# A change to a kernel

A Trainium2 kernel in Tile. Each change is traced through the code before it is run; then its result is given, and at the end why.

## The inputs

From the reference program:

~~~python
D_MODEL = 1024
BATCH = 1
SEQ = 512
DEPTH = 2
GRID_W = 64
CTX_LEN = 256
N_HEADS = 8
HEAD_DIM = 64
V_DIM = 2 * HEAD_DIM
QK_W = N_HEADS * 2 * HEAD_DIM
ATTN_W = N_HEADS * V_DIM
Q_BLOCK = 128
ROPE_BASE = 10000.0
ROPE_AXIS_DIM = HEAD_DIM // 2
SSM_W = D_MODEL // 2
SSM_GROUP = 16
SSM_GROUPS = SSM_W // SSM_GROUP
SSM_STATE = 64
N_GROUPS = 4
EXPERTS_PER_GROUP = 8
N_EXPERTS = N_GROUPS * EXPERTS_PER_GROUP
TOP_K = 2
EXPERT_HIDDEN = D_MODEL // 2
MOE_BLOCK = 128
KVU_W = QK_W + ATTN_W + SSM_W
IN_W = KVU_W + QK_W + 2 * D_MODEL
ALPHA = (2.0 * DEPTH) ** 0.25
BETA = (8.0 * DEPTH) ** -0.25
LN_EPS = 1e-5
MOD_INIT = 0.5
kernel_name = 'hybrid_diffattn_s5_hmoe_prefix_trunk'
~~~

The reference program's inputs, by name, type and shape:

~~~text
x: float32 [1, 512, 1024]
c: float32 [1, 1024]
ctx: float32 [1, 256, 1024]
c_ctx: float32 [1024]
w_mod: float32 [2, 1024, 6144]
b_mod: float32 [2, 6144]
w_in: float32 [2, 1024, 5632]
lam_q1: float32 [2, 64]
lam_k1: float32 [2, 64]
lam_q2: float32 [2, 64]
lam_k2: float32 [2, 64]
subln_g: float32 [2, 128]
ssm_a_re: float32 [2, 2, 32, 64]
ssm_a_im: float32 [2, 2, 32, 64]
ssm_log_dt: float32 [2, 2, 32]
ssm_b_re: float32 [2, 2, 32, 64, 16]
ssm_b_im: float32 [2, 2, 32, 64, 16]
ssm_c_re: float32 [2, 2, 32, 16, 64]
ssm_c_im: float32 [2, 2, 32, 16, 64]
ssm_d: float32 [2, 512]
w_glu: float32 [2, 512, 512]
b_glu: float32 [2, 512]
w_pa: float32 [2, 1024, 1024]
w_ps: float32 [2, 512, 1024]
w_o: float32 [2, 1024, 1024]
ln1_g: float32 [2, 1024]
ln1_b: float32 [2, 1024]
router_g_w: float32 [2, 1024, 4]
router_g_b: float32 [2, 4]
router_e_w: float32 [2, 1024, 32]
router_e_b: float32 [2, 32]
moe_w1: float32 [2, 32, 1024, 512]
moe_w3: float32 [2, 32, 1024, 512]
moe_w2: float32 [2, 32, 512, 1024]
ln2_g: float32 [2, 1024]
ln2_b: float32 [2, 1024]
~~~

## The kernel

This version passes the check below. Parts that the changes do not touch are left out, as marked.

~~~python
import math
from contextlib import ExitStack
import numpy as np
import concourse.bass as bass
from concourse import mybir
F32 = mybir.dt.float32
F32R = mybir.dt.float32r
I32 = mybir.dt.int32
AF = mybir.ActivationFunctionType
ALU = mybir.AluOpType
AX = mybir.AxisListType
PSUM = bass.MemoryType.PSUM
DRAM = bass.MemoryType.DRAM
P = 128
D = 1024
LAT = 512
CTX = 256
TOK = LAT + CTX
DEPTH = 2
NH = 8
G = 32
NST = 64
GC = 16
STEP = 8
NBLK = TOK // STEP
NCTXB = CTX // STEP
NE = 32
FF = 512
LN_EPS = 1e-5
SMALL = 64
# ... lines 31 to 40 left out
def _layout(inp):
# ... lines 42 to 54 left out
    kq = [pairs(wk), pairs(wq), wv.reshape(DEPTH, D, 4, 256)]
    cols.append(np.stack(kq, axis=3).reshape(DEPTH, D, 12, 256))
# ... lines 57 to 107 left out
    rope = np.stack([np.tile(np.cos(ang), (4, 1)), np.tile(np.sin(ang), (4, 1))], axis=1)
# ... lines 109 to 112 left out
class Tags:
    def __init__(self, pool, bufs):
        self.p, self.bufs = pool, bufs
    def tile(self, shape, dtype, name, tag, bufs=None):
        return self.p.tile(shape, dtype, name=name, tag=tag, bufs=bufs or self.bufs[tag])
class Trunk:
    def __init__(self, ctx, tc, a):
# ... lines 120 to 122 left out
        self.cp = ctx.enter_context(tc.tile_pool(name="cp", reuse_waits="tile", bufs=1))
        self.dp = ctx.enter_context(tc.tile_pool(name="dp", reuse_waits="tile", bufs=1, space=DRAM))
# ... lines 125 to 129 left out
        self.ident, self.tri, self.sel2, self.eye16 = k[:, 0:128], k[:, 128:256], k[:, 256:258], k[:, 272:288]
        self.mhalf = cp.tile([P, 1], F32, name="mhalf")
        nc.vector.memset(self.mhalf, -0.5)
        self.ones = cp.tile([P, P], F32, name="ones")
# ... lines 134 to 146 left out
    def pool(self, es, name, bufs=1, **kw):
        if "space" not in kw:
            kw["reuse_waits"] = "tile"
        return es.enter_context(self.tc.tile_pool(name=name, bufs=bufs, **kw))
    def fill(self, n=1):
        while n and self.fillers:
            try:
                next(self.fillers[0])
                n -= 1
            except StopIteration:
                self.fillers.pop(0)
    def split(self, hi, lo, src, eng=None):
        nc = self.nc
        nc.scalar.activation(hi, src, AF.Copy)
        (eng or nc.gpsimd).tensor_tensor(lo, src, hi.bitcast(F32), op=ALU.subtract)
# ... lines 162 to 177 left out
    def mod_init(self, l0_only=False):
# ... lines 179 to 182 left out
        nc.scalar.activation(th, cr, AF.Tanh, scale=0.5)
# ... lines 184 to 188 left out
        for l in range(DEPTH):
            self.modc.append(cp.tile([P, 16, 2], F32, name=f"modc{l}"))
# ... lines 191 to 194 left out
    def mod_chunk(self, l, n):
        nc, a = self.nc, self.a
        raws = []
        for h in range(2):
            raw = self.wr.tile([P, 4, 256], F32, name="raw", tag="raw")
# ... lines 200 to 224 left out
    def make_hx(self, l):
        nc, a, pp = self.nc, self.a, self.pp
        self.hh = self.hp.tile([P, 8, TOK], F32R, name="hh")
        self.hl = self.hp.tile([P, 8, TOK], F32R, name="hl")
        xs = []
        for t in range(6):
            x = self.xp.tile([P, D], F32, name=f"x{t}", tag=f"x{t}")
            if l == 0:
                src = a["ctx"][t * P:(t + 1) * P] if t < 2 else a["x"][(t - 2) * P:(t - 1) * P]
            else:
                src = self.d_x[1][t * P:(t + 1) * P]
# ... lines 236 to 249 left out
    def w_chunk(self, src, pool=None, tag="w{}"):
        nc = self.nc
        hi, lo = [], []
        n = 256
        for h in range(src.shape[1] // 1024):
            raw = self.wr.tile([P, 4, 256], F32, name="raw", tag="raw")
            nc.sync.dma_start(raw.rearrange("p k c -> p (k c)"), src[:, h * 1024:(h + 1) * 1024])
            wh = (pool or self.wp).tile([P, 4, 256], F32R, name="wh", tag=tag.format("h", h))
            wl = (pool or self.wp).tile([P, 4, 256], F32R, name="wl", tag=tag.format("l", h))
            self.split(wh, wl, raw)
            hi += [wh[:, k] for k in range(4)]
            lo += [wl[:, k] for k in range(4)]
        return hi, lo
    def mm3(self, ps, lhs, rhs, first, last):
        nc = self.nc
        (ah, al), (bh, bl) = lhs, rhs
        nc.tensor.matmul(ps, ah, bh, start=first, stop=False)
        nc.tensor.matmul(ps, ah, bl, start=False, stop=False)
        nc.tensor.matmul(ps, al, bh, start=False, stop=last)
    def proj_t(self, ps, w, lo, hi):
        for k in range(8):
            self.mm3(ps, (w[0][k], w[1][k]), (self.hh[:, k, lo:hi], self.hl[:, k, lo:hi]), k == 0, k == 7)
# ... lines 272 to 275 left out
    def ssm_params(self, l):
# ... lines 277 to 281 left out
        are, aim, dt = t32("are"), t32("aim"), t32("dt")
# ... lines 283 to 293 left out
        v.tensor_tensor(er, are, dt, op=ALU.mult)
# ... lines 295 to 297 left out
        v.tensor_scalar(n, n, ROUND, None, ALU.subtract)
# ... lines 299 to 316 left out
        v.tensor_tensor(t1, are, are, op=ALU.mult)
        v.tensor_tensor(t2, aim, aim, op=ALU.mult)
        v.tensor_tensor(den, t1, t2, op=ALU.add)
        v.reciprocal(den, den)
        am = t32("am")
        v.tensor_scalar(am, pr[:, 1], 1.0, None, ALU.subtract)
        v.tensor_tensor(t1, am, are, op=ALU.mult)
# ... lines 324 to 328 left out
        v.tensor_tensor(fi, t1, t2, op=ALU.subtract)
        v.tensor_tensor(fi, fi, den, op=ALU.mult)
        q = tp.tile([P, 4, G], F32, name="q")
        def cmul(orr, oi, xr, xi, yr, yi, tmp, eng=v):
            eng.tensor_tensor(orr, xr, yr, op=ALU.mult)
            eng.tensor_tensor(tmp, xi, yi, op=ALU.mult)
            eng.tensor_tensor(orr, orr, tmp, op=ALU.subtract)
# ... lines 336 to 348 left out
        for i, t in enumerate((pr, pi)):
# ... lines 350 to 355 left out
            self.p9.append(p9)
            self.pw.append(pw)
# ... lines 358 to 366 left out
    def ssm_in(self, ch, eng):
        nc, pp, st = self.nc, self.pp, self.st
        g0 = 4 * ch
        W = [st.tile([P, 4, 8, GC], F32, name=f"W{i}", tag=f"W{i}", bufs=2) for i in range(2)]
        tmp = st.tile([P, 4, 8, GC], F32, name="Wt", tag="Wt" + ("v" if eng is nc.vector else "p"))
# ... lines 372 to 376 left out
        for i in range(2):
            ps = pp.tile([P, 512], F32, name="Bps", tag="s")
            for g in range(4):
                nc.tensor.transpose(ps[:, g * P:(g + 1) * P], W[i][:, g].rearrange("p s c -> p (s c)"), self.ident)
            b = st.tile([P, 4, P], F32, name=f"B{i}", tag=f"B{i}", bufs=8)
            nc.scalar.copy(b.rearrange("p g n -> p (g n)"), ps)
            B.append(b)
        return B
    def ssm_v(self, ch, B):
        nc, pp = self.nc, self.pp
        g0 = 4 * ch
        V = self.V
        for gg in range(2):
# ... lines 390 to 395 left out
            nc.scalar.copy(V[0:64, :, gs], pv[0:64])
            nc.vector.tensor_copy(V[64:128, :, gs, 0:NCTXB], pv[64:128, :, :, NCTXB - 1::-1])
            nc.vector.tensor_copy(V[64:128, :, gs, NCTXB:NBLK], pv[64:128, :, :, NBLK - 1:NCTXB - 1:-1])
    def ssm_scan(self, eng):
        st, V = self.st, self.V
        for i in range(1, NBLK):
            t1 = self.sp.tile([P, 2, G], F32, name="sc1", tag="sc1", bufs=2)
            t2 = self.sp.tile([P, 2, G], F32, name="sc2", tag="sc2", bufs=2)
            prev = V[:, :, :, i - 1]
            eng.tensor_tensor(t1, prev, self.A8r, op=ALU.mult)
            eng.tensor_tensor(t2, prev[:, ::-1], self.A8i, op=ALU.mult)
            eng.tensor_tensor(t1, t1, V[:, :, :, i], op=ALU.add)
            eng.tensor_tensor(V[:, :, :, i], t1, t2, op=ALU.add)
    def ssm_kern(self, ch, eng):
        nc, pp, st = self.nc, self.pp, self.st
        g0 = 4 * ch
        T = [st.tile([P, 4, 9, GC], F32, name=f"T{i}", tag=f"T{i}", bufs=2) for i in range(2)]
        tmp = st.tile([P, 4, 9, GC], F32, name="Tt", tag="Tt" + ("v" if eng is nc.vector else "p"))
# ... lines 414 to 416 left out
        self.cmul(T[0], T[1], x[0], x[1], y[0], y[1], tmp, eng)
        Gt = [st.tile([P, 4, 8, GC], F32, name=f"G{i}", tag=f"G{i}", bufs=self.gbufs) for i in range(2)]
        nc.scalar.copy(Gt[0][0:64], T[0][0:64, :, 1:9])
        nc.scalar.copy(Gt[0][64:128], T[0][64:128, :, 0:8])
        nc.scalar.activation(Gt[1][0:64], T[1][0:64, :, 1:9], AF.Copy, scale=-1.0)
        nc.scalar.activation(Gt[1][64:128], T[1][64:128, :, 0:8], AF.Copy, scale=-1.0)
        E = self.E
        for i in range(2):
            nc.vector.tensor_copy(E[i][0:64, :, 7:15], T[i][0:64, :, 0:8])
            nc.vector.tensor_copy(E[i][64:128, :, 0:8], T[i][64:128, :, 1:9])
# ... lines 427 to 432 left out
        nc.scalar.copy(L, ps[:, 0:240])
# ... lines 434 to 440 left out
    def ssm_out(self, ch, Gt, M, Yj):
        nc, pp, st = self.nc, self.pp, self.st
        g0 = 4 * ch
        X = st.tile([P, 2, 4, NBLK], F32, name="X", tag="X", bufs=2)
        V = self.V
        gs = slice(g0, g0 + 4)
        nc.gpsimd.memset(X[0:64, :, :, 0:1], 0.0)
        nc.gpsimd.memset(X[64:128, :, :, NCTXB - 1:NCTXB], 0.0)
        nc.scalar.copy(X[0:64, :, :, 1:NBLK], V[0:64, :, gs, 0:NBLK - 1])
        nc.vector.tensor_copy(X[64:128, :, :, 0:NCTXB - 1], V[64:128, :, gs, NCTXB - 2::-1])
        nc.vector.tensor_copy(X[64:128, :, :, NCTXB:NBLK], V[64:128, :, gs, NBLK - 2:NCTXB - 2:-1])
        ps = pp.tile([P, 512], F32, name="Yps", tag="s")
        for g in range(4):
            o = ps[0:NBLK, g * P:(g + 1) * P]
            nc.tensor.matmul(o, X[:, 0, g], Gt[0][:, g].rearrange("p s c -> p (s c)"), start=True, stop=False)
            nc.tensor.matmul(o, X[:, 1, g], Gt[1][:, g].rearrange("p s c -> p (s c)"), start=False, stop=False)
# ... lines 457 to 459 left out
    def gelu(self, y, t):
        nc = self.nc
        nc.scalar.activation(t, y, AF.Square)
        nc.gpsimd.tensor_scalar(t, t, 0.044715, 1.0, ALU.mult, ALU.add)
        nc.vector.tensor_tensor(t, t, y, op=ALU.mult)
        nc.scalar.activation(t, t, AF.Tanh, scale=GELU_C)
        nc.gpsimd.tensor_scalar(t, t, 0.5, 0.5, ALU.mult, ALU.add)
        nc.vector.tensor_tensor(y, y, t, op=ALU.mult)
    def u_proj(self, l):
        nc, pp = self.nc, self.pp
        for n in range(2):
            w = self.w_chunk(self.a["w_in"][l, n])
            for t in range(6):
                u = self.st.tile([P, 256], F32, name="u", tag="u", bufs=2)
                ps = pp.tile([P, 512], F32, name="ups", tag="pj")
                self.proj_r(ps[:, 0:256], w, t)
                nc.scalar.copy(u, ps[:, 0:256])
                nc.sync.dma_start(self.d_u[t * P:(t + 1) * P, n * 256:(n + 1) * 256], u)
    def u_turn(self, ch):
# ... lines 479 to 484 left out
        for g in range(4):
            nc.tensor.transpose(ps[:, g * NBLK:(g + 1) * NBLK], ug[:, g].rearrange("p s c -> p (s c)"), self.ident[0:NBLK, 0:NBLK])
        nc.vector.tensor_copy(self.U[:, 4 * ch:4 * ch + 4].rearrange("p g j -> p (g j)"), ps[:, 0:4 * NBLK])
    def mixers(self, l, own):
        nc, a, tc, pool = self.nc, self.a, self.tc, self.pool
        lo = self.segs(l)[0][0]
        with ExitStack() as es:
            self.pp = Tags(pool(es, "pp1", space=PSUM), {"pj": 3, "s": 3, "T": 1, "O": 1})
            self.mtags = "T", "O"
            self.gp = pool(es, "gp")
            with ExitStack() as e1:
                self.sp = pool(e1, "ssm_p")
                with ExitStack() as et:
                    self.spt = pool(et, "ssm_pt", side="right")
# ... lines 499 to 504 left out
                with ExitStack() as e2:
                    self.st = pool(e2, "ssm_t", side="right")
                    engs = [nc.gpsimd if ch in (2, 5, 7) else nc.vector for ch in range(8)]
                    B = [self.ssm_in(ch, engs[ch]) for ch in range(3)]
                    with ExitStack() as ex:
                        self.xp = pool(ex, "xp", side="right")
                        if own:
                            self.mod_init()
                            for n in range(8):
                                self.mod_chunk(l, n)
                        self.make_hx(l)
                    self.U = eu.tile([P, G, NBLK], F32, name="U")
                    self.V = pool(e1, "ssm_v").tile([P, 2, G, NBLK], F32, name="V")
                    self.u_proj(l)
                    self.fillers = [self.both(self.gates(l), self.mod_chunks(l, 8, 24 if own else 8))]
                    for ch in range(3, 8):
                        B.append(self.ssm_in(ch, engs[ch]))
                    self.fill(1)
                    for ch in range(8):
                        self.u_turn(ch)
                        self.ssm_v(ch, B[ch])
                        self.fill(ch % 2)
                self.st = st = pool(e1, "ssm_o", side="right")
                self.gbufs = 3
                self.E = [st.tile([P, 4, 15, GC], F32, name=f"E{i}") for i in range(2)]
                for t in self.E:
                    nc.gpsimd.memset(t, 0.0)
                K = [self.ssm_kern(ch, nc.gpsimd) for ch in range(2)]
                self.ssm_scan(nc.vector)
                K.append(self.ssm_kern(2, nc.gpsimd))
                self.fill(7)
                for ct in range(4):
                    Yj = st.tile([NBLK, 8, P], F32, name="Yj", tag="Yj")
                    for h in range(2):
                        ch = 2 * ct + h
                        if ch + 3 < 8:
                            K.append(self.ssm_kern(ch + 3, nc.gpsimd if ch == 2 else nc.vector))
                        self.ssm_out(ch, *K[ch], Yj[:, :, 64 * h:64 * h + 64])
                        self.fill(1)
                    y = st.tile([P, NBLK, 8], F32, name="y", tag="y")
                    for sh in range(2):
                        ps = self.pp.tile([P, 512], F32, name="ytp", tag="s")
                        for s in range(4):
                            nc.tensor.transpose(ps[:, s * NBLK:(s + 1) * NBLK], Yj[:, 4 * sh + s], self.ident[0:NBLK, 0:NBLK])
                        nc.scalar.copy(y[:, :, 4 * sh:4 * sh + 4].rearrange("p j s -> p s j"), ps[:, 0:4 * NBLK].rearrange("p (s j) -> p s j", s=4))
                    y = y.rearrange("p j s -> p (j s)")[:, lo:]
                    t = st.tile([P, TOK], F32, name="yt", tag="yt")
                    self.gelu(y, t[:, lo:])
                    nc.sync.dma_start(self.d_y[ct][:, lo:], y)
            self.glu(l)
    @staticmethod
    def both(a, b):
        for _ in a:
            next(b, None)
            yield
        yield from b
    def gates(self, l):
        nc, a = self.nc, self.a
        lo = self.segs(l)[0][0]
        for q, n4 in ((q, n4) for q in (1, 0) for n4 in range(4)):
            for n in range(2):
                w = self.w_pair(a["w_in"][l, 2 + 4 * q + n4][:, n * 1024:(n + 1) * 1024])
                g = self.gp.tile([P, TOK], F32, name="gt", tag="gt", bufs=1)
                for s0, s1 in self.segs(l):
                    ps = self.pp.tile([P, 512], F32, name="gps", tag="pj")
                    self.proj_t(ps[:, 0:s1 - s0], w, s0, s1)
                    nc.scalar.activation(g[:, s0:s1], ps[:, 0:s1 - s0], AF.Tanh, scale=0.5)
                nc.gpsimd.tensor_scalar(g[:, lo:], g[:, lo:], 0.5, 0.5, ALU.mult, ALU.add)
                nc.sync.dma_start(self.d_gate[q, 2 * n4 + n][:, lo:], g[:, lo:])
                yield
    def lam(self, l, lam_init):
        nc, ap = self.nc, self.ap
        r = ap.tile([P, 4, 64], F32, name="lamr")
        nc.scalar.dma_start(r.rearrange("p i d -> p (i d)"), self.a["lam"][l].rearrange("i d -> (i d)")[None, :].to_broadcast([P, 256]))
        e = ap.tile([P, 2], F32, name="lame")
        pr = ap.tile([P, 2, 64], F32, name="lamp")
        rr = r.rearrange("p (i t) d -> p i t d", t=2)
        nc.vector.tensor_tensor(pr, rr[:, :, 0], rr[:, :, 1], op=ALU.mult)
        nc.vector.tensor_reduce(e, pr, axis=AX.X, op=ALU.add)
        self.exp(ap, e)
# ... lines 585 to 737 stand in the diff
        t = pool.tile([P, D], F32, name=name, tag=tag or name)
        self.nc.sync.dma_start(t, src.to_broadcast([P, D]))
        return t
    def modrow(self, pool, l, v, sec, name, tag=None):
        return self.row(pool, name, self.d_mod[l][v:v + 1, sec * D:(sec + 1) * D], tag)
    def w_pair(self, src):
        nc = self.nc
        raw = self.wr.tile([P, 8, P], F32, name="raw", tag="raw")
        nc.sync.dma_start(raw.rearrange("p k c -> p (k c)"), src)
        wh = self.wp.tile([P, 8, P], F32R, name="wh", tag="wh")
        wl = self.wp.tile([P, 8, P], F32R, name="wl", tag="wl")
        self.split(wh, wl, raw)
        return [wh[:, k] for k in range(8)], [wl[:, k] for k in range(8)]
    def glu(self, l):
        nc, pp, a = self.nc, self.pp, self.a
        with ExitStack() as es:
            gq = self.pool(es, "gq")
            lo = self.segs(l)[0][0]
            b = gq.tile([P, 4], F32, name="bglu")
            nc.scalar.dma_start(b, a["b_glu"][l])
            nc.vector.tensor_scalar(b, b, 0.5, None, ALU.mult)
            gh, gl, sh, sl = (gq.tile([P, 4, TOK], F32R, name=n) for n in ("gh", "gl", "sh", "sl"))
            gs = []
            for ct in range(4):
                y = gq.tile([P, TOK], F32, name="gy", tag="gy", bufs=4)
                nc.sync.dma_start(y[:, lo:], self.d_y[ct][:, lo:])
                self.split(gh[:, ct, lo:], gl[:, ct, lo:], y[:, lo:], nc.vector)
                gs.append(y)
            for n2 in range(2):
                w = self.w_pair(a["w_glu"][l, n2])
                for n in range(2):
                    nn = 2 * n2 + n
                    t = gq.tile([P, TOK], F32, name="gs_", tag="gt_", bufs=2)
                    for s0, s1 in self.segs(l):
                        ps = pp.tile([P, 512], F32, name="glps", tag="pj")
                        for k in range(4):
                            self.mm3(ps[:, 0:s1 - s0], (w[0][4 * n + k], w[1][4 * n + k]), (gh[:, k, s0:s1], gl[:, k, s0:s1]), k == 0, k == 3)
                        nc.scalar.activation(t[:, s0:s1], ps[:, 0:s1 - s0], AF.Tanh, bias=b[:, nn:nn + 1], scale=0.5)
                    nc.gpsimd.tensor_scalar(t[:, lo:], t[:, lo:], 0.5, 0.5, ALU.mult, ALU.add)
                    nc.vector.tensor_tensor(t[:, lo:], t[:, lo:], gs[nn][:, lo:], op=ALU.mult)
                    self.split(sh[:, nn, lo:], sl[:, nn, lo:], t[:, lo:], nc.vector)
            for n in range(8):
                if n % 2 == 0:
                    w = self.w_pair(a["w_ps"][l, n // 2])
                    self.fill(1)
                g = gq.tile([P, TOK], F32, name="gs", tag="gs", bufs=2)
                nc.sync.dma_start(g[:, lo:], self.d_gate[1, n][:, lo:])
                for s0, s1 in self.segs(l):
                    ps = pp.tile([P, 512], F32, name="psps", tag="pj")
                    o = 4 * (n % 2)
                    for k in range(4):
                        self.mm3(ps[:, 0:s1 - s0], (w[0][o + k], w[1][o + k]), (sh[:, k, s0:s1], sl[:, k, s0:s1]), k == 0, k == 3)
                    nc.vector.tensor_tensor(g[:, s0:s1], g[:, s0:s1], ps[:, 0:s1 - s0], op=ALU.mult)
                nc.sync.dma_start(self.d_ms[n][:, lo:], g[:, lo:])
    def branches(self, l):
        nc, pp, a = self.nc, self.pp, self.a
        lo = self.segs(l)[0][0]
        with ExitStack() as es:
            bq = self.pool(es, "bq")
            ath, atl = self.ath, self.atl
            for n in range(8):
                w = self.w_pair(a["w_pa"][l, n])
                ga = bq.tile([P, TOK], F32, name="ga", tag="ga", bufs=2)
                ms = bq.tile([P, TOK], F32, name="ms", tag="ms", bufs=2)
                nc.sync.dma_start(ga[:, lo:], self.d_gate[0, n][:, lo:])
                nc.sync.dma_start(ms[:, lo:], self.d_ms[n][:, lo:])
                for s0, s1 in self.segs(l):
                    pa = pp.tile([P, 512], F32, name="paps", tag="pj")
                    for k in range(8):
                        self.mm3(pa[:, 0:s1 - s0], (w[0][k], w[1][k]), (ath[:, k, s0:s1], atl[:, k, s0:s1]), k == 0, k == 7)
                    nc.vector.tensor_tensor(ga[:, s0:s1], ga[:, s0:s1], pa[:, 0:s1 - s0], op=ALU.mult)
                nc.vector.tensor_tensor(ga[:, lo:], ga[:, lo:], ms[:, lo:], op=ALU.add)
                self.split(self.mh[:, n, lo:], self.ml[:, n, lo:], ga[:, lo:], nc.vector)
    def norm(self, pool, z, out):
        nc = self.nc
        st = pool.tile([P, 2, 6], F32, name="bst", tag="bst", bufs=2)
        for h in range(2):
# ... lines 815 to 821 left out
        nc.scalar.activation(out, z, AF.Identity, bias=r[:, 1:2], scale=r[:, 0:1])
    def out_proj(self, l, g1, w):
        nc, pp, a, op = self.nc, self.pp, self.a, self.op
        tiles = list(range(6) if l == 0 else range(2, 6))
        w = w + [self.w_chunk(a["w_o"][l, c], op, f"wo{c}" + "{}{}") for c in (2, 3)]
        z = {}
        def load(t):
            z[t] = op.tile([P, D], F32, name="z", tag="z", bufs=2)
            if l == 0:
                src = a["ctx"][t * P:(t + 1) * P] if t < 2 else a["x"][(t - 2) * P:(t - 1) * P]
            else:
                src = self.d_x[1][t * P:(t + 1) * P]
            nc.sync.dma_start(z[t], src)
# ... lines 835 to 843 left out
        for v in ((1, 0) if l == 0 else (0,)):
            gs[v] = self.modrow(op, l, v, 4, f"sc{v}")
# ... lines 846 to 853 left out
        def chunk(c, t):
            ps = pp.tile([P, 512], F32, name="ops", tag="pj")
            for k in range(8):
                self.mm3(ps[:, 0:256], (self.mh[:, k, t * P:(t + 1) * P], self.ml[:, k, t * P:(t + 1) * P]), (w[c][0][k], w[c][1][k]), k == 0, k == 7)
# ... lines 858 to 861 left out
        def finish(t):
# ... lines 863 to 873 left out
            lp = pp.tile([P, 512], F32, name="lps", tag="O")
            for k0 in (0, 4):
                T = pp.tile([P, 512], F32, name="hT", tag="T")
                for k in range(4):
                    nc.tensor.transpose(T[:, k * P:(k + 1) * P], h[:, (k0 + k) * P:(k0 + k + 1) * P], self.ident)
                hT = op.tile([P, 4, P], F32, name="hTs", tag="hTs", bufs=2)
                nc.scalar.copy(hT.rearrange("p k t -> p (k t)"), T)
                for k in range(4):
                    nc.tensor.matmul(lp[:, 0:36], hT[:, k], rw[:, k0 + k], start=k0 + k == 0, stop=k0 + k == 7)
# ... lines 883 to 886 left out
        for i, t in enumerate(tiles):
# ... lines 888 to 895 left out
    def merge(self, l, ea):
        with ExitStack() as es:
            self.pp = Tags(self.pool(es, "pp3", space=PSUM), {"pj": 4, "T": 2, "O": 2})
            wo = self.pool(es, "wo")
            mm = self.pool(es, "mm")
            self.mh = mm.tile([P, 8, TOK], F32R, name="mh")
            self.ml = mm.tile([P, 8, TOK], F32R, name="ml")
            self.branches(l)
            w = [self.w_chunk(self.a["w_o"][l, c], wo, f"wo{c}" + "{}{}") for c in range(2)]
            g1 = {v: self.modrow(wo, l, v, 2, f"g1{v}") for v in ((1, 0) if l == 0 else (0,))}
            ea.close()
            self.op = self.pool(es, "op", side="right")
            self.out_proj(l, g1, w)
    def dense(self, l, lam_init, alone=False):
        own = l == 0 or alone
        with ExitStack() as es, ExitStack() as ea, ExitStack() as eh:
            self.wr = self.pool(es, "wr", 2)
            self.wp = self.pool(es, "wp", 3)
            self.mp = self.pool(es, "mp", 1)
            self.hp = self.pool(eh, "hp", side="right")
            self.mixers(l, own)
            if l == 0:
                self.fillers.append(self.mod_chunks(1, 0, 24))
            self.attention(l, lam_init, eh, ea)
            self.merge(l, ea)
    def route(self, l):
        nc, pp, rp, rt = self.nc, self.pp, self.rp, self.rt
# ... lines 923 to 926 left out
        def tl(shape, name, pool=None, dt=F32):
            return (pool or rt).tile([P] + list(shape), dt, name=name)
        def first_max(vals, n, name, pool=None):
            m = tl([nt], name + "m", pool)
            v.tensor_reduce(m, vals, axis=AX.X, op=ALU.max)
# ... lines 932 to 935 left out
            v.tensor_reduce(mi, c, axis=AX.X, op=ALU.min)
# ... lines 937 to 941 left out
        es = tl([nt, 8], "es")
        v.tensor_reduce(es, t4.rearrange("p t g e -> p t e g"), axis=AX.X, op=ALU.add)
        m1, O1 = first_max(es, 8, "r1")
        es2 = tl([nt, 8], "es2")
        v.scalar_tensor_tensor(es2, O1, -3.0e38, es, ALU.mult, ALU.add)
        m2, O2 = first_max(es2, 8, "r2")
        E = []
        for i, O in enumerate((O1, O2)):
            e = tl([nt, 4, 8], f"E{i}")
            v.tensor_tensor(e, bc(G_[:, :, :, None], [P, nt, 4, 8]), bc(O[:, :, None, :], [P, nt, 4, 8]), op=ALU.mult)
            E.append(e.rearrange("p t g e -> p t (g e)"))
# ... lines 953 to 961 left out
        nc.tensor.matmul(pos[:, 0:n_], self.ones, Mc[:, 0:nt].rearrange("p t e -> p (t e)"), start=False, stop=True)
        cps = pp.tile([P, 512], F32, name="cps", tag="hs1")
        nc.tensor.matmul(cps[:, 0:NE], self.ones, Mc[:, nt], start=True, stop=True)
# ... lines 965 to 973 left out
        for i in range(2):
            v.tensor_tensor_scan(inc[:, i], bc(self.ones[:, 0:1], [P, NE]), R[:, 2 * i], 0.0, ALU.mult, ALU.add)
            v.tensor_tensor(R[:, 2 * i + 1], inc[:, i], R[:, 2 * i], op=ALU.subtract)
# ... lines 977 to 979 left out
        v.scalar_tensor_tensor(d, R[:, 1], float(P), base, ALU.mult, ALU.subtract)
# ... lines 981 to 985 left out
        for i in range(2):
            v.tensor_tensor(M, E[i], pb, op=ALU.mult)
            v.tensor_reduce(sl[:, i], M, axis=AX.X, op=ALU.add)
        hi, lo, tid = tl([2, nt], "hi"), tl([2, nt], "lo"), tl([nt], "tid")
        v.tensor_scalar(hi, sl, 0.5, 1.0 / P, ALU.add, ALU.mult)
        v.tensor_scalar(hi, hi, 0.5, ROUND, ALU.subtract, ALU.add)
        v.tensor_scalar(hi, hi, ROUND, None, ALU.subtract)
        v.scalar_tensor_tensor(lo, hi, -float(P), sl, ALU.mult, ALU.add)
# ... lines 994 to 996 left out
        for i in range(2):
            for t in range(nt):
                ol = rt.tile([P, P], F32, name="ol", tag="ol", bufs=2)
                oh = rt.tile([P, 2, nch], F32, name="ohi", tag="ohi", bufs=2)
                v.tensor_scalar(ol, self.iota, lo[:, i, t:t + 1], None, ALU.is_equal)
                v.tensor_scalar(oh[:, 0], self.iota[:, 0:nch], hi[:, i, t:t + 1], tid[:, t:t + 1], ALU.is_equal, ALU.mult)
                v.tensor_scalar(oh[:, 1], self.iota[:, 0:nch], hi[:, i, t:t + 1], -float((2 - i) * nt * P), ALU.is_equal, ALU.mult)
                nc.tensor.matmul(ip[:, 0:2 * nch], ol, oh.rearrange("p i n -> p (i n)"), start=i + t == 0, stop=i == 1 and t == nt - 1)
        self.idx = rp.tile([P, nch], I32, name="idx")
        self.odx = rp.tile([P, nch], I32, name="odx")
        fx = rt.tile([P, nch], F32, name="fx")
# ... lines 1008 to 1013 left out
        col = rt.tile([NE, 8], F32, name="col")
# ... lines 1015 to 1019 left out
        tab = rt.tile([NE, NE + 2 * nbig], F32, name="tab")
# ... lines 1021 to 1029 left out
        nc.tensor.matmul(tp[0:1, 0:NE + 2 * nbig], self.ones[0:NE, 0:1], tab, start=True, stop=True)
# ... lines 1031 to 1039 left out
        v.tensor_tensor(ge.rearrange("p (t g) -> p t g", g=4), lg[:, :, 0:4], bc(gm[:, :, None], [P, nt, 4]), op=ALU.subtract)
# ... lines 1041 to 1050 left out
    def experts(self, l):
        nc, tc, pp, a = self.nc, self.tc, self.pp, self.a
# ... lines 1053 to 1056 left out
        S = SMALL
        def load(i, hi, engines=None):
            kw = {} if engines is None else {"engines": engines}
            return nc.values_load(self.regs[0:1, i:i + 1], min_val=0, max_val=hi, skip_runtime_bounds_check_because=why, **kw)
        ns, nb, nm, npair = load(o, NE), load(o + 1, nbig), load(o + 2, NE), load(o + 3, nbig)
# ... lines 1062 to 1069 left out
        def weights(e, names):
            for n in names:
                k = 4 if n == "2" else 8
                src = a["moe_w" + n][l, bass.ds(e, 1)].rearrange("o (k p) f -> p (o k) f", p=P)
# ... lines 1074 to 1096 left out
        def turn_small(i):
            if i < NE:
                x, ident = xsmall(i)
# ... lines 1100 to 1111 left out
        class Small:
# ... lines 1113 to 1128 left out
            def turn(me):
                turn_small(me.i + 1)
                gather_small(me.i + 2)
# ... lines 1132 to 1147 left out
        class Big:
# ... lines 1149 to 1160 left out
            def turn(me):
                turn_big(me.i + 1)
                gather_big(me.i + 2)
# ... lines 1164 to 1181 left out
        def switch(i):
            if i < nbig:
                first = load(NE + nbig + i, 1)
                with tc.If(first > 0):
                    e = load(NE + i, NE - 1, [ET.SP])
                    for n in "132":
                        k = 4 if n == "2" else 8
                        src = a["moe_w" + n][l, bass.ds(e, 1)].rearrange("o (k p) f -> p (o k) f", p=P)
# ... lines 1190 to 1244 left out
        tiles = list(range(6)) if l == 0 else list(range(2, 6))
# ... lines 1246 to 1264 left out
    def moe(self, l, out):
        tc = self.tc
        with ExitStack() as es:
            self.rp = es.enter_context(tc.tile_pool(name="rp2", reuse_waits="tile", bufs=1))
            with ExitStack() as e2:
                self.pp = e2.enter_context(tc.tile_pool(name="ppm", reuse_waits="tile", bufs=1, space=PSUM))
                with tc.tile_pool(name="rt", reuse_waits="tile", bufs=1) as self.rt:
                    self.route(l)
                self.Ap = e2.enter_context(tc.tile_pool(name="Ap", bufs=1))
                self.wk = e2.enter_context(tc.tile_pool(name="wk", reuse_waits="tile", bufs=1))
# ... lines 1275 to 1278 left out
            with tc.tile_pool(name="cb", reuse_waits="tile", bufs=1) as self.cb:
                self.combine(l, out)
    def trunk(self, out):
        for l in range(DEPTH):
            lam_init = 0.8 - 0.6 * math.exp(-0.3 * l)
            with ExitStack() as es:
                tc = self.tc
                self.rp = es.enter_context(tc.tile_pool(name="rp", reuse_waits="tile", bufs=1))
# ... lines 1287 to 1305 left out
~~~

## The check

Each version is built for the chip and then run in the instruction-level simulator with its race detector on. The run must end, and the outputs must be finite and agree with the reference within bounds. A version can fail by a data race, a semaphore race, a deadlock, NaN or inf, wrong values, a read of memory that it has not written, or a refusal by the build. The simulator fills memory that was never written with NaN and refuses most reads of bytes that still belong to an earlier tile. Tile gives a tile its slot at its first write; tiles of one tag take their slots in the order in which the code first writes them, while other ready work may be reordered; a deadlock over slots is found when the kernel is built. The race detector takes semaphore waits and drains, with what follows from them, as order. Queue order serves between TensorE's matmuls and transposes, except in the row-tile case below; on another engine it does not order a compute instruction's write after an earlier compute instruction's read, whatever the distance. It also counts as data races, when nothing orders them, two engines on one PSUM bank and 32-partition quadrant, reads included; two matmuls from different row tiles of one tiling mode into one bank and quadrant; and two Pool instructions in which different Q7 cores both read or both write the same 16 partitions, the cores being counted from each operand's start partition. A wait on an engine's compute instruction covers its earlier compute instructions. Most reads of SBUF or PSUM bytes last written under another tensor's name are refused, padding included.

## Change 1, to the kernel above

~~~diff
--- before.py
+++ after.py
@@ -585,153 +585,224 @@
         self.lamc = ap.tile([P, 1], F32, name="lamc")
         nc.vector.tensor_tensor(self.lamc, e[:, 0:1], e[:, 1:2], op=ALU.subtract)
         nc.vector.tensor_scalar(self.lamc, self.lamc, lam_init, None, ALU.add)
-    def qk(self, l, j, which):
+    def w_load(self):
+        if self.wsrc:
+            raw = self.wr.tile([P, 1024], F32, name="raw", tag="raw")
+            self.nc.sync.dma_start(raw, self.wsrc.pop(0))
+            self.wraw.append(raw)
+    def w_split(self):
+        if self.wraw:
+            wh = self.wp.tile([P, 1024], F32R, name="wh", tag="wh")
+            wl = self.wp.tile([P, 1024], F32R, name="wl", tag="wl")
+            self.split(wh, wl, self.wraw.pop(0))
+            self.wready.append((wh, wl))
+            self.w_load()
+    def w_views(self, n):
+        wh, wl = self.wready.pop(0)
+        return [[t[:, i * n:(i + 1) * n] for i in range(1024 // n)] for t in (wh, wl)]
+    def group(self, l, j):
         nc, pp, bp = self.nc, self.pp, self.bp
-        q = which == "q"
-        src = self.a["w_in"][l, 10 + 3 * j + (1 if q else 0)]
-        sc = 0.125 if q else 1.0
-        lo = CTX if q and l == DEPTH - 1 else 0
-        hi = [bp.tile([P, TOK], F32R, name=f"fh{n}", tag=f"fh{n}", bufs=2) for n in range(2)]
-        lw = [bp.tile([P, TOK], F32R, name=f"fl{n}", tag=f"fl{n}", bufs=2) for n in range(2)]
         cos, sin = self.rope[:, 0], self.rope[:, 1]
-        f, t = ([bp.tile([P, LAT], F32, name=f"{m}{n}", tag=f"{m}{n}") for n in range(2)] for m in ("f", "rt"))
-        for n in range(2):
-            w = self.w_pair(src[:, n * 1024:(n + 1) * 1024])
-            p_ = pp.tile([P, 512], F32, name="qkps", tag="pj")
-            self.proj_t(p_, w, CTX, TOK)
-            nc.vector.scalar_tensor_tensor(f[n], p_, sc, cos, ALU.mult, ALU.mult)
-            nc.vector.scalar_tensor_tensor(t[1 - n], p_, sc, sin, ALU.mult, ALU.mult)
-            yield
-            if lo == 0:
-                p_ = pp.tile([P, 512], F32, name="qkpc", tag="pj")[:, 0:CTX]
-                self.proj_t(p_, w, 0, CTX)
-                nc.scalar.activation(hi[n][:, 0:CTX], p_, AF.Copy, scale=sc)
-                nc.vector.scalar_tensor_tensor(lw[n][:, 0:CTX], p_, sc, hi[n][:, 0:CTX].bitcast(F32), ALU.mult, ALU.subtract)
+        self.parts[j] = {}
+        for which in "kq":
+            sc = 0.125 if which == "q" else 1.0
+            lo = CTX if which == "q" and l == DEPTH - 1 else 0
+            hi = [bp.tile([P, TOK], F32R, name=f"fh{n}", tag=f"fh{n}", bufs=2) for n in range(2)]
+            lw = [bp.tile([P, TOK], F32R, name=f"fl{n}", tag=f"fl{n}", bufs=2) for n in range(2)]
+            f, t = ([bp.tile([P, LAT], F32, name=f"{m}{n}", tag=f"{m}{n}") for n in range(2)] for m in ("f", "rt"))
+            for n in range(2):
+                w = self.w_views(P)
+                p_ = pp.tile([P, 512], F32, name="qkps", tag="pj")
+                for k in range(8):
+                    self.mm3(p_, (w[0][k], w[1][k]), (self.hh[:, k, CTX:], self.hl[:, k, CTX:]), k == 0, k == 7)
+                    if k == 3:
+                        yield
+                self.w_split()
+                if which == "q" and n == 1:
+                    self.w_split()
                 yield
-        for n in range(2):
-            nc.gpsimd.tensor_tensor(f[n], f[n], t[n], op=ALU.subtract if n == 0 else ALU.add)
-            self.split(hi[n][:, CTX:], lw[n][:, CTX:], f[n], nc.vector if n else nc.gpsimd)
-        plan = [("Q", (hi[0], hi[1], lw[0], lw[1]))] if q else [("KH", hi + hi), ("KL", lw + lw)]
-        for h in range(2):
-            for name, src in plan:
-                t = bp.tile([P, 2, TOK], F32R, name=name, tag=name, bufs=2)
-                for m in range(2):
-                    i = 2 * h + m
-                    for b in range(4):
-                        nc.sync.dma_start(t[32 * b:32 * b + 32, m, lo:].bitcast(F32), src[b][32 * i:32 * i + 32, lo:].bitcast(F32))
-                self.heads[2 * j + h][name] = t
-    def vproj(self, l, j):
-        nc, pp, bp = self.nc, self.pp, self.bp
-        w = self.w_chunk(self.a["w_in"][l, 12 + 3 * j])
+                nc.vector.scalar_tensor_tensor(f[n], p_, sc, cos, ALU.mult, ALU.mult)
+                nc.vector.scalar_tensor_tensor(t[1 - n], p_, sc, sin, ALU.mult, ALU.mult)
+                if lo == 0:
+                    p_ = pp.tile([P, 512], F32, name="qkpc", tag="pj")[:, 0:CTX]
+                    self.proj_t(p_, w, 0, CTX)
+                    yield
+                    nc.scalar.activation(hi[n][:, 0:CTX], p_, AF.Copy, scale=sc)
+                    nc.vector.scalar_tensor_tensor(lw[n][:, 0:CTX], p_, sc, hi[n][:, 0:CTX].bitcast(F32), ALU.mult, ALU.subtract)
+            for n in range(2):
+                nc.gpsimd.tensor_tensor(f[n], f[n], t[n], op=ALU.subtract if n == 0 else ALU.add)
+                self.split(hi[n][:, CTX:], lw[n][:, CTX:], f[n], nc.vector if n else nc.gpsimd)
+            self.parts[j][which] = hi, lw
+        w = [a + b for a, b in zip(self.w_views(256), self.w_views(256))]
         v = [[bp.tile([P, 6, P], F32R, name=n, tag=n, bufs=3) for n in ("vh", "vl")] for h in range(2)]
+        self.parts[j]["v"] = v
         for t in range(6):
             ps = pp.tile([P, 512], F32, name="vps", tag="pj")
             self.proj_r(ps[:, 0:256], w, t)
+            if t == 1:
+                self.w_split()
+            yield
             for h in range(2):
                 self.split(v[h][0][:, t], v[h][1][:, t], ps[:, h * P:(h + 1) * P], nc.vector)
-            yield
-        for h in range(2):
-            self.heads[2 * j + h]["V"] = v[h]
-    def group(self, l, j):
-        yield from self.qk(l, j, "k")
-        yield from self.qk(l, j, "q")
-        yield from self.vproj(l, j)
-    def attend(self, h, t0, nk):
-        nc, pp, bp = self.nc, self.pp, self.bp
-        KH, KL, Q, (vh, vl) = (self.heads[h][n] for n in ("KH", "KL", "Q", "V"))
-        nkey = nk * P
-        ah = bp.tile([P, 6, 256], F32R, name="ah", tag="ah")
-        al = bp.tile([P, 6, 256], F32R, name="al", tag="al")
-        for s in range(2):
-            q0 = t0 + s * P
-            pm, rz = [], []
+    def stack(self, l, h):
+        nc, bp = self.nc, self.bp
+        (kh, kl), (qh, ql) = (self.parts[h // 2][n] for n in "kq")
+        lo = CTX if l == DEPTH - 1 else 0
+        out = []
+        for name, src, lo in (("KH", kh + kh, 0), ("KL", kl + kl, 0), ("Q", qh + ql, lo)):
+            t = bp.tile([P, 2, TOK], F32R, name=name, tag=name, bufs=2)
             for m in range(2):
-                S = pp.tile([P, 1024], F32, name="S", tag="S")
-                for c0 in range(0, nkey, 512):
-                    c1 = min(c0 + 512, nkey)
-                    nc.tensor.matmul(S[:, c0:c1], Q[:, m, q0:q0 + P], KH[:, m, c0:c1], start=True, stop=False)
-                    nc.tensor.matmul(S[:, c0:c1], Q[:, m, q0:q0 + P], KL[:, m, c0:c1], start=False, stop=True)
-                nm = bp.tile([P, 1], F32, name="nm", tag="nm", bufs=4)
-                nc.vector.tensor_reduce(nm, S[:, 0:nkey], axis=AX.X, op=ALU.max, negate=True)
-                p_ = bp.tile([P, TOK], F32, name=f"p{m}", tag=f"p{m}", bufs=2)
-                z = bp.tile([P, 1], F32, name="z", tag="z", bufs=4)
-                nc.scalar.activation(p_[:, 0:nkey], S[:, 0:nkey], AF.Exp, bias=nm, accum_out=z)
-                r = bp.tile([P, 1], F32, name="rz", tag="rz", bufs=4)
-                nc.vector.reciprocal(r, z)
-                pm.append(p_[:, 0:nkey])
-                rz.append(r)
-            nc.vector.tensor_tensor(rz[1], rz[1], self.lamc, op=ALU.mult)
-            nc.vector.tensor_scalar(pm[1], pm[1], rz[1], None, ALU.mult)
-            nc.vector.scalar_tensor_tensor(pm[0], pm[0], rz[0], pm[1], ALU.mult, ALU.subtract)
-            for k0 in range(0, nk, 4):
-                k1 = min(k0 + 4, nk)
-                T = pp.tile([P, 512], F32, name="T", tag="T" if k0 == 0 else "pj")
-                for k in range(k0, k1):
-                    nc.tensor.transpose(T[:, (k - k0) * P:(k - k0 + 1) * P], pm[0][:, k * P:(k + 1) * P], self.ident)
-                Tv = T[:, 0:(k1 - k0) * P].rearrange("p (k q) -> p k q", q=P)
-                self.split(ah[:, k0:k1, s * P:(s + 1) * P], al[:, k0:k1, s * P:(s + 1) * P], Tv, nc.vector)
-            yield
-        O = pp.tile([P, 512], F32, name="O", tag="O")
-        for k in range(nk):
-            self.mm3(O[:, 0:256], (vh[:, k], vl[:, k]), (ah[:, k], al[:, k]), k == 0, k == nk - 1)
-        o = bp.tile([P, 256], F32, name="o", tag="o")
-        sq = bp.tile([P, 256], F32, name="sq", tag="sq")
-        nc.scalar.copy(o, O[:, 0:256])
-        nc.scalar.activation(sq, O[:, 0:256], AF.Square)
+                i = 2 * (h % 2) + m
+                for b in range(4):
+                    nc.sync.dma_start(t[32 * b:32 * b + 32, m, lo:].bitcast(F32), src[b][32 * i:32 * i + 32, lo:].bitcast(F32))
+            out.append(t)
+        self.heads[h] = out
+    def attention(self, l, lam_init, eh, ea):
+        nc, a = self.nc, self.a
+        with ExitStack() as es:
+            pp = self.pp = Tags(self.pool(es, "pp2", space=PSUM), {"pj": 2, "S": 2, "T": 1, "O": 1})
+            self.mtags = "pj", "pj"
+            bp = self.bp = self.ap = self.pool(es, "bp")
+            self.rope = bp.tile([P, 2, LAT], F32, name="rope")
+            nc.sync.dma_start(self.rope, a["rope"])
+            self.lam(l, lam_init)
+            sub = bp.tile([P, 1], F32, name="sub")
+            nc.scalar.dma_start(sub, a["subln"][l])
+            nc.vector.tensor_scalar(sub, sub, 1.0 - lam_init, None, ALU.mult)
+            es.enter_context(self.tc.manual_schedule())
+            self.heads, self.parts = {}, {}
+            self.wsrc = [a["w_in"][l, 10 + 3 * j + c][:, n * 1024:(n + 1) * 1024] for j in range(4) for c in (0, 1, 2) for n in range(2)]
+            self.wraw, self.wready = [], []
+            self.w_load()
+            self.w_load()
+            self.w_split()
+            for _ in self.group(l, 0):
+                pass
+            self.stack(l, 0)
+            self.stack(l, 1)
+            units = []
+            for h in range(NH):
+                for t0, nk in ((CTX, 6), (CTX + 256, 6)) + (((0, 2),) if l < DEPTH - 1 else ()):
+                    pair = {"h": h, "t0": t0, "nk": nk}
+                    units += [(pair, 0), (pair, 1)]
+            per = len(units) // 4
+            more, quota = None, 0
+            prev = done = None
+            for u, (p, s) in enumerate(units + [(None, 0)] * 3):
+                j, i = divmod(u, per)
+                if i == 0:
+                    for _ in more or ():
+                        pass
+                    if j == 3:
+                        eh.close()
+                        at = self.pool(ea, "at", side="right")
+                        self.ath, self.atl = (at.tile([P, 8, TOK], F32R, name=n) for n in ("ath", "atl"))
+                    more = self.group(l, j + 1) if j < 3 else self.heads_back(l) if j == 3 else iter(())
+                steps = 2 if i < per // 2 else 1
+                if l and j < 3:
+                    steps = 2
+                cur = self.scores(p, s) if p else None
+                if done:
+                    self.values(done)
+                next(more, None)
+                if cur:
+                    self.soften(cur)
+                if done:
+                    self.norm1(done)
+                if prev:
+                    self.turn(prev, cur)
+                if steps > 1:
+                    next(more, None)
+                if j >= 3:
+                    self.fill(2)
+                if done:
+                    self.norm2(done, sub)
+                done = prev["pair"] if prev and prev["s"] == 1 else None
+                prev = cur
+                if p and s == 1 and p is units[(p["h"] + 1) * per // 2 - 1][0] and p["h"] + 2 < NH:
+                    while "q" not in self.parts[p["h"] // 2 + 1]:
+                        next(more)
+                    self.stack(l, p["h"] + 2)
+            while self.fillers:
+                self.fill(1)
+    def scores(self, p, s):
+        nc, bp = self.nc, self.bp
+        KH, KL, Q = self.heads[p["h"]]
+        q0, nkey = p["t0"] + s * P, p["nk"] * P
+        cur = {"pair": p, "s": s, "p": [], "z": [], "S": []}
+        for m in range(2):
+            S = self.pp.tile([P, 1024], F32, name="S", tag="S")
+            for c0 in range(0, nkey, 512):
+                c1 = min(c0 + 512, nkey)
+                nc.tensor.matmul(S[:, c0:c1], Q[:, m, q0:q0 + P], KH[:, m, c0:c1], start=True, stop=False)
+                nc.tensor.matmul(S[:, c0:c1], Q[:, m, q0:q0 + P], KL[:, m, c0:c1], start=False, stop=True)
+            nm = bp.tile([P, 1], F32, name="nm", tag="nm", bufs=4)
+            nc.vector.tensor_reduce(nm, S[:, 0:nkey], axis=AX.X, op=ALU.max, negate=True)
+            e = bp.tile([P, TOK], F32, name=f"p{m}", tag=f"p{m}", bufs=2 - m)
+            z = bp.tile([P, 1], F32, name="z", tag="z", bufs=4)
+            nc.scalar.activation(e[:, 0:nkey], S[:, 0:nkey], AF.Exp, bias=nm, accum_out=z)
+            cur["p"].append(e[:, 0:nkey])
+            cur["z"].append(z)
+            cur["S"].append(S)
+        return cur
+    def soften(self, cur):
+        nc, bp = self.nc, self.bp
+        (p0, p1), r = cur["p"], []
+        for m in range(2):
+            r.append(bp.tile([P, 1], F32, name="rz", tag="rz", bufs=4))
+            nc.vector.reciprocal(r[m], cur["z"][m])
+        nc.vector.tensor_tensor(r[1], r[1], self.lamc, op=ALU.mult)
+        nc.vector.tensor_scalar(p1, p1, r[1], None, ALU.mult)
+        nc.vector.scalar_tensor_tensor(p0, p0, r[0], p1, ALU.mult, ALU.subtract)
+    def turn(self, u, cur):
+        nc, bp, p, s = self.nc, self.bp, u["pair"], u["s"]
+        if s == 0:
+            p["ah"] = bp.tile([P, 6, 256], F32R, name="ah", tag="ah")
+            p["al"] = bp.tile([P, 6, 256], F32R, name="al", tag="al")
+        for k0 in range(0, p["nk"], 4):
+            k1 = min(k0 + 4, p["nk"])
+            if k0 == 0:
+                T = self.pp.tile([P, 512], F32, name="T", tag="T")
+            else:
+                T = u["S"][1][:, 768:1024] if cur is None else cur["S"][1][:, 768:1024]
+            for k in range(k0, k1):
+                nc.tensor.transpose(T[:, (k - k0) * P:(k - k0 + 1) * P], u["p"][0][:, k * P:(k + 1) * P], self.ident)
+            Tv = T[:, 0:(k1 - k0) * P].rearrange("p (k q) -> p k q", q=P)
+            self.split(p["ah"][:, k0:k1, s * P:(s + 1) * P], p["al"][:, k0:k1, s * P:(s + 1) * P], Tv, nc.vector)
+    def values(self, p):
+        nc, bp = self.nc, self.bp
+        vh, vl = self.parts[p["h"] // 2]["v"][p["h"] % 2]
+        O = p["O"] = self.pp.tile([P, 512], F32, name="O", tag="O")
+        for k in range(p["nk"]):
+            self.mm3(O[:, 0:256], (vh[:, k], vl[:, k]), (p["ah"][:, k], p["al"][:, k]), k == 0, k == p["nk"] - 1)
+        p["o"] = bp.tile([P, 256], F32, name="o", tag="o")
+        p["sq"] = bp.tile([P, 256], F32, name="sq", tag="sq")
+        nc.scalar.copy(p["o"], O[:, 0:256])
+        nc.scalar.activation(p["sq"], O[:, 0:256], AF.Square)
+    def norm1(self, p):
+        nc, O, sq = self.nc, p["O"], p["sq"]
         for i in range(2):
             nc.tensor.matmul(O[:, 256 + i:257 + i], sq[:, i * P:(i + 1) * P], self.ones[:, 0:1], start=True, stop=True)
-        r = bp.tile([P, 2], F32, name="hr", tag="hr", bufs=2)
+        r = self.bp.tile([P, 2], F32, name="hr", tag="hr", bufs=2)
         nc.vector.tensor_scalar(r, O[:, 256:258], 1.0 / P, LN_EPS, ALU.mult, ALU.add)
         nc.gpsimd.tensor_tensor(r, r, bc(self.mhalf, [P, 2]), op=ALU.pow)
         for i in range(2):
             nc.gpsimd.tensor_scalar(sq[:, i * P:(i + 1) * P], self.ident, r[:, i:i + 1], 1.0, ALU.mult, ALU.mult)
-        nc.tensor.matmul(O[:, 256:512], self.ones, sq, start=True, stop=True)
-        nc.vector.scalar_tensor_tensor(o, o, self.sub, O[:, 256:512], ALU.mult, ALU.mult)
+    def norm2(self, p, sub):
+        nc, O, o, h, t0 = self.nc, p["O"], p["o"], p["h"], p["t0"]
+        nc.tensor.matmul(O[:, 256:512], self.ones, p["sq"], start=True, stop=True)
+        nc.vector.scalar_tensor_tensor(o, o, sub, O[:, 256:512], ALU.mult, ALU.mult)
         if h < 6:
             nc.sync.dma_start(self.d_o[h][:, t0:t0 + 256], o)
         else:
             self.split(self.ath[:, h, t0:t0 + 256], self.atl[:, h, t0:t0 + 256], o)
-    def attention(self, l, lam_init, eh, ea):
-        with ExitStack() as es:
-            self.pp = Tags(self.pool(es, "pp2", space=PSUM), {"pj": 2, "S": 2, "T": 1, "O": 1})
-            self.mtags = "pj", "pj"
-            self.bp = self.pool(es, "bp")
-            self.ap = self.bp
-            self.rope = self.bp.tile([P, 2, LAT], F32, name="rope")
-            self.nc.sync.dma_start(self.rope, self.a["rope"])
-            self.lam(l, lam_init)
-            self.sub = self.bp.tile([P, 1], F32, name="sub")
-            self.nc.scalar.dma_start(self.sub, self.a["subln"][l])
-            self.nc.vector.tensor_scalar(self.sub, self.sub, 1.0 - lam_init, None, ALU.mult)
-            self.heads = [{} for h in range(NH)]
-            for _ in self.group(l, 0):
-                pass
-            for j in range(4):
-                if j == 3:
-                    eh.close()
-                    at = self.pool(ea, "at", side="right")
-                    self.ath, self.atl = (at.tile([P, 8, TOK], F32R, name=n) for n in ("ath", "atl"))
-                nxt = self.group(l, j + 1) if j < 3 else self.heads_back(l)
-                for h in (2 * j, 2 * j + 1):
-                    parts = [(CTX, 6), (CTX + 256, 6)]
-                    if l < DEPTH - 1:
-                        parts.append((0, 2))
-                    for i, p in enumerate(parts):
-                        for s, _ in enumerate(self.attend(h, *p)):
-                            next(nxt, None)
-                            if s == 0:
-                                self.fill(1 if j < 3 else 2)
-                for _ in nxt:
-                    pass
-            while self.fillers:
-                self.fill(1)
     def heads_back(self, l):
         lo = self.segs(l)[0][0]
         for h in range(6):
-            o = self.bp.tile([P, TOK], F32, name="oh", tag="p0", bufs=2)
+            o = self.bp.tile([P, TOK], F32, name="oh", tag="fh0", bufs=2)
             self.nc.sync.dma_start(o[:, lo:], self.d_o[h][:, lo:])
+            yield
             self.split(self.ath[:, h, lo:], self.atl[:, h, lo:], o[:, lo:])
-            yield
     def segs(self, l):
         return ((0, CTX), (CTX, TOK)) if l == 0 else ((CTX, TOK),)
     def row(self, pool, name, src, tag=None):
~~~

### Trace

1. The hunk in order.
 - `w_load`, `w_split`, `w_views`: a weight queue over tags `raw` (2 slots) and `wh`/`wl` (3 slots).
 - `group`: `qk` and `vproj` merged, with more yields; tags `fh*`/`fl*` (2), `f*`/`rt*` (1), `vh`/`vl` (3), PSUM `pj` (2).
 - `stack`: the DMAs into `KH`, `KL`, `Q` (2 each) become a separate step.
 - `attention`: a pipeline over 128-row units, entered under `manual_schedule()`.
 - `scores`, `soften`, `turn`, `values`, `norm1`, `norm2`: the old `attend` cut in pieces; `p1` drops to one slot, and the second half of the transposes goes into columns 768:1024 of an `S` tile.
 - `heads_back`: tag `fh0`, with a yield between load and split.

2. PSUM count: `pj` 2 banks, `S` 2 × 2 banks, `T` 1, `O` 1, which is 8. That is all of PSUM and unchanged.

3. Weight queue. At the start, two loads, then `w_split` makes ready #0 and loads raw #2 into the slot freed by that split. In a group, K n=0 pops #0 and splits #1; K n=1 pops 1 and splits 2; q n=0 pops 2 and splits 3; q n=1 pops 3 and splits 4 and 5; V pops 4 and 5, and at `t == 1` splits 6. At split 5 the live pairs are 3 (its matmuls already issued), 4 and 5. At split 6 they are 4, 5 and 6. Three slots hold. The 24 sources are consumed as 6 per group over 4 groups. This closes.

4. The `S` tail. Scores fill columns 0:768, so 768:1024 shares the second bank with columns 512:768. `turn(prev, cur)` comes after `scores(cur)` and its Exp is traced. The transposes have no accumulation to preserve, and scores of that tile are complete. Does a start flag or collision hurt? `scores` has already traced the reduce and the Exp that read that bank, and Tile orders same-bank accesses of different engines within a tensor. With `cur is None`, `u["S"]` is the newest `S` tile, still held. For layer 0 the last unit has `nk` = 2, so only `T` is used. This closes.

5. Unit buffers. `p1` is written by `scores` and last read by `soften` in the same trip. `p0` of unit u is last read in `turn` at trip u+1, and unit u+2 reuses the slot. `ah` of a pair is read by `values` at the head of the trip in which `turn` allocates the next one. `O`, `o` and `sq` live within one trip. The trailing trips: the last unit is turned at trip N, its values come at N+1. Closed by the order in the loop body.

6. `KH`/`KL`/`Q`. `stack(h+2)` comes after the last scores of head h. Heads h and h+1 hold two slots, and head h's readers are all traced earlier. `fh*`: group j's K and q pair occupies both slots; `stack(2j+1)` comes in the last trip of phase j-1, and group j+1 starts in phase j. For the last layer `Q` is written and read from CTX on. This closes.

7. `heads_back` reads `d_o[5]` in phase 3. Trip 36 loads h0, h1; trip 37 h2, h3; trip 38 h4, h5. Head 5's last `norm2` is traced at trip 37, so the write precedes the read.

8. V slots: `vh`/`vl` have `bufs=3`, two tiles per group. Heads 0 and 1 take two slots, head 2 the third, and head 3 needs head 0's. Is head 0 finished when head 3's V is first written? The calls must be counted for layer 0.
 - Yields in `group`: K has per n one at `k == 3`, one after `w_split`, one after the context projection, so 6. q has 6 more, so 12. V yields after each projection: the 13th yield follows t=0's matmuls, and the 14th call runs `self.split(v[h][0][:, t], v[h][1][:, t], ...)` for h = 0 and 1.
 - `per` = 12, and `steps` is 2 while i < 6. Trips 0 to 5 make 12 calls, stopping at q's last yield, before `self.parts[j][which] = hi, lw`.
 - At the end of trip 5 head 0's last unit is scored, and `while "q" not in ...` makes the 13th call, which sets q and stops at V's t=0 yield. `stack(2)` follows.
 - Trip 6: `scores` of head 1; `done` is None because `prev` at trip 5 was unit 4 with s = 0. `next(more, None)` is the 14th call: it writes head 2's and head 3's V.

9. Head 0's last readers: its last pair is units 4 and 5. Unit 5 is turned in trip 6, after the 14th call; `done` is set at the end of trip 6; `values(done)` reads head 0's `vh`, `vl` in trip 7. So at the first write of head 3's V, heads 0, 1 and 2 all still need theirs: four live tiles in three slots.

10. Can the write simply wait? `split` begins with `nc.scalar.activation(hi, src, AF.Copy)` on ScalarE, whose queue the Trainium skill gives as strict FIFO (PSUM page). That write of head 3's `vh` waits for the release of head 0's, which waits for the `values` matmuls of trip 7. Those need `ah` of unit 5, written by `self.split(p["ah"]...)` in trip 6's `turn`, another ScalarE activation later in code order. In code order the cycle is closed: V write → values → `ah` split → behind the V write.

11. Could reordering save it? A free scheduler could move `turn` and `values` ahead, since neither depends on head 3's V. But these instructions are traced under `self.tc.manual_schedule()`, whose name and place indicate that written order is kept. Its body is not printed, so this is the one uncertain link.

12. Layer 1: `per` = 8, yields 6 + 4; trips 0 to 3 make 8 calls, the while loop makes calls 9 to 11, and call 12 in trip 4 writes V, with head 0's `values` in trip 5. The same overlap by one trip. The old code wrote V only in its 10th call or so, after head 0's six, and without a fixed schedule.

13. Remaining places. The fillers before attention number 1+4+7+8+4 = 24, against 16 gate steps, so no gate is left to read `hh` after `eh.close()`. The pool op `pow` and the multiplies on GpSimd use SBUF operands only; PSUM sources in `split` go to VectorE. `pj` holds one group tile across a yield with two slots. Nothing else turns up.

14. Weighing: the one fault found is the V ring, one slot short on the fixed order in both layers, met first in layer 0, phase 0, trip 6. The forecast is a slot deadlock, found at the build, unless the manual mode still reorders around it.

Verdict before the run: it deadlocks (chance of passing: 21 in 100).

### Result

The version deadlocked.

~~~text
DeadlockException: Deadlock detected!
Tile vh_5381 (needed by I-5457, InstActivation from kernel.py::160) is waiting for a slot of tag 'vh' (without tag= or offset=, a tile's tag is its name) of pool 'bp' (bufs=3); all of that tag's slots are held by vh_4592, vh_4594, vh_5379.
Tile raw_5488 (needed by I-5489, InstDMACopy from kernel.py::591) is waiting for a slot of tag 'raw' (without tag= or offset=, a tile's tag is its name) of pool 'wr' (bufs=2); all of that tag's slots are held by raw_5312, raw_5318.
If the tiles on a line above must be live at the same time, raise bufs= for their tag or give some of them another tag.
  line 1373, in kernel: with tile.TileContext(nc) as tc:
~~~

## Trying a fix

Steps 8 to 10 found it: vh_4592, vh_4594 and vh_5379 are heads 0, 1 and 2, and vh_5381 is head 3. The `raw` line follows from it: raw_5488 needs a split queued behind I-5457. Group calls must pause for trip `per // 2`, costing no SBUF.

~~~diff
--- before.py
+++ after.py
@@ -702,8 +702,11 @@
                 if l and j < 3:
                     steps = 2
+                if j < 3 and i == per // 2:
+                    steps = 0
                 cur = self.scores(p, s) if p else None
                 if done:
                     self.values(done)
-                next(more, None)
+                if steps:
+                    next(more, None)
                 if cur:
                     self.soften(cur)
~~~

Head 3's first V write moves to trip 7, after `values(done)` has read head 0's V; in layer 1 it moves from trip 4 to trip 5. Later phases repeat the pattern, and the drain at `i == 0` finishes the group. No buffer grows. A `pj` tile merely waits one more trip. The remaining risk is a hidden fault in the `S` tail, or in closing and opening pools under the manual schedule. Chance of passing: 77 in 100.

The patched version passed the check.

The pass confirms that pausing the group's calls in trip `per // 2` frees head 0's slot in time; the patched version was not run on a chip. The patch cures the fault, giving up that trip's overlap and leaving layer 0's last group call to the drain. The cause's "must pause" is too strong: only the V write has to wait, and a fourth slot is untested. Layer 1's pause was not tested alone.

## Why change 1 failed

The deciding rule, that a first write needs a free slot, comes from the message and the check, and the order from the code. Before the change nothing delayed the reader by a trip: `attend` traced a pair's value matmuls before the next pair, so head 0 had been read before the group wrote head 3's V. The body of `manual_schedule()` is not printed. The deadlock, and the pass after a patch that only moves group calls later, fit the written order being kept.

On a chip. The build stops while the instructions are being ordered, so no program exists and nothing reaches a chip.

The trace in hindsight. Steps 8 to 10 decided it and hold: the 14th call in trip 6, head 0's `values` in trip 7, and the ScalarE order.

Step 12 is false in "only in its 10th call or so". In the old code the first V split falls in the 9th call in layer 0 (4 + 4 yields before it) and in the 7th in layer 1 (4 + 2). "After head 0's six" holds for layer 0 alone: in layer 1 head 0 has two parts and makes four calls.

Step 3 is false for layer 0 in "its matmuls already issued": after split 5 the context projection `self.proj_t(p_, w, 0, CTX)` still reads pair 3. Three pairs are live there either way, so its count of three slots holds.

Step 11 rested on the name of `manual_schedule()`, whose body is not printed. The failed build settles that no reordering rescued the V write. That build does not show the layer 1 overlap of step 12, since it stopped in layer 0; the patched version passed with the pause in both layers. The trace did not name the `raw` wait.

To carry over. When a pipeline delays a consumer by a trip under a fixed instruction order, count the producer's generator calls against the trip of the last read of the tile whose slot each first write needs, and check every layer's own `per` and yield count.
